# A change to a kernel

A Trainium2 kernel in raw Bass. Each change is traced through the code before it is run; then its result is given, and at the end why.

## The inputs

From the reference program:

~~~python
D_MODEL = 1024
BATCH = 1
SEQ = 1024
DEPTH = 1
GLA_HEADS = 4
GLA_DK = 64
GLA_DV = 128
GLA_QK_WIDTH = GLA_HEADS * GLA_DK
GLA_WIDTH = GLA_HEADS * GLA_DV
GATE_RANK = 16
GATE_NORMALIZER = 16.0
CHUNK = 64
CONV_WIDTH = D_MODEL // 2
CONV_GROUPS = 8
CONV_K = 3
MIX_WIDTH = GLA_WIDTH + CONV_WIDTH
D_FF = int(math.ceil(8 * D_MODEL / 3 / 256) * 256)
NORM_EPS = 1e-6
COL_Q = GLA_QK_WIDTH
COL_K = GLA_QK_WIDTH
COL_V = GLA_WIDTH
COL_G = GLA_WIDTH
COL_A = GATE_RANK
COL_CB = CONV_WIDTH
COL_CC = CONV_WIDTH
COL_CH = CONV_WIDTH
IN_COLS = COL_Q + COL_K + COL_V + COL_G + COL_A + COL_CB + COL_CC + COL_CH
CHUNK_2 = 128
A_WIDTH = D_MODEL
A_GROUPS = 8
A_GROUP_DIM = A_WIDTH // A_GROUPS
N_HEADS = 16
HEAD_DIM = 64
B_WIDTH = N_HEADS * HEAD_DIM
DILATED_PATTERNS = ((128, 1), (512, 4), (2048, 16))
BLOCK = 128
N_BRANCHES = 2
EPS = 1e-6
NEG_INF = -1e30
IN_COLS_2 = 3 * A_WIDTH + 4 * B_WIDTH + N_BRANCHES * D_MODEL
_drawn_inputs = setup_inputs
def setup_inputs(seed=0):
    out = dict(first_inputs(seed))
    for name, value in second_inputs(seed + 1).items():
        if name != "x":
            out[name + "_2"] = value
    return out
def setup_inputs(seed=0):
    import zlib
    import numpy as np
    out = dict(_drawn_inputs(seed))
    spreads = {}
    factors = {'b_gate': 8.0,
     'gla_norm_g': 6.447,
     'norm2_g': 4.673,
     'norm_f_g': 2.711,
     'b_s_2': 8.289,
     'g_v_2': 24.472}
    for name, (base, spread) in spreads.items():
        noise = np.random.default_rng([zlib.crc32(name.encode()), seed]).standard_normal(out[name].shape)
        drawn = base * np.exp(spread * noise) if base else spread * noise
        out[name] = __import__('jax').numpy.asarray(drawn.astype(out[name].dtype))
    for name, factor in factors.items():
        out[name] = (out[name] * factor).astype(out[name].dtype)
    return out
~~~

## The kernel

This version passes the check below. Parts that the changes do not touch are left out, as marked.

~~~python
import concourse.bass as bass
from concourse import mybir
from contextlib import ExitStack
import numpy as np
P = 128
D = 1024
S = 1024
KT = D // P
HALF = 512
EPS = 1e-6
GLA_HEADS, DK, DV, CHUNK, RANK = 4, 64, 128, 64, 16
NCH = S // CHUNK
NBLK = S // P
D_FF = 2816
HEADS, DH = 16, 64
PAIRS = HEADS // 2
U_A = 0
U_Q, U_K, U_V, U_G = 1, 3, 5, 9
U_CONV = 13
U_OUT = 25
FFN = [(33, 8, 49), (57, 8, 73), (81, 6, 93)]
U_AV = 101
U_QKV = 109
U_AU = 133
U_ATT = 141
U_PA, U_PB, U_WO = 173, 181, 189
UNITS = 197
V_G1, V_BG, V_GN, V_CW, V_G2, V_GF, V_H2, V_GV, V_FIN, V_SL = 0, 8, 10, 11, 23, 31, 39, 47, 55, 63
VECS = V_SL + HEADS
class Unit:
    def __init__(self, c, reg=None, a=0):
        self.c, self.reg, self.a = c, reg, a
    def plus(self, n):
        return Unit(self.c + n, self.reg, self.a)
    @property
    def slot(self):
        return self.c % 2
    def count(self, n=0):
        return self.c + n if self.reg is None else self.reg * self.a + (self.c + n)
    def turn(self, scale, n):
        k = scale * (self.c // 2 + n)
        return k if self.reg is None else self.reg * (scale * self.a // 2) + k
class Pair:
    def __init__(self, off, reg=None):
        self.off, self.reg = off, reg
    def count(self, per, k):
        k += per * self.off
        return k if self.reg is None else self.reg * per + k
    def unit(self, m):
        c = U_ATT + 4 * self.off + m
        return Unit(c) if self.reg is None else Unit(c, self.reg, 4)
    def index(self, per=1, k=0):
        return self.count(per, k)
    def before(self):
        return Pair(self.off - 1, self.reg)
def after(pair, m):
    return (pair, 1) if m == 1 else (Pair(pair.off + 1, pair.reg), 0)
def steps_before(m):
    return 12 * (m // 2) + 4 * (m % 2)
def chunks_of(m):
    sb = m % 2
    return [(i, c, min(HALF, (i + 1) * P - c)) for i in range(4 * sb, 4 * sb + 4)
            for c in range(0, (i + 1) * P, HALF)]
PE_STEPS = [
# ... lines 65 to 67 left out
PE_STEPS = [x.split("/") for x in PE_STEPS]
ACT_STEPS = [
# ... lines 70 to 72 left out
DVE_STEPS = [
# ... lines 74 to 76 left out
PE_REST = "t0 t1//o0 t2//o1 t3//o2 t4//o3 t5//o4 t6//o5 t7//o6//o7//".split("/")
REST = "X0 O p0 X1 p1 w z X2 p2 X3 p3 X4 p4 X5 p5 X6 p6 X7 p7"
def steps(text, before=True, done=True, head=True, first=True):
    for x in text.split():
        kind, n = x[0], int(x[1:] or 0)
        if not ((kind in "topwlzamd" and not before) or (kind in "Oy" and not done)
                or (kind in "bqk" and not head) or (kind == "v" and not first)):
            yield kind, n
AT_Z = 3
AT_TURN = {6: (0, 1, 2, 3), 7: (4, 5, 6, 7), 8: (8, 9), 9: (10, 11)}
AT_KV = (10, 11)
AT_SCORES = (12, 14, 16, 18)
AT_O = (13, 15, 17, 19)
AT_NORM = (14, 16, 18, 20)
ENDED_BY_DVE, ENDED_BY_ACT = (0, 1, 2, 4, 5, 7), (3, 6)
AT_SILU = 12
AT_SPLIT = {21: (0, 1, 2), 22: (3, 4), 23: (5, 6), 24: (7,)}
GD_ALL = 14
def two_blocks(nc, xT, weights, vecs, gate_up, mix_w, mix_b, dist, logm, ident, out):
    f32, f32r = mybir.dt.float32, mybir.dt.float32r
    ALU = mybir.AluOpType
    ACT = mybir.ActivationFunctionType
    ctx = ExitStack()
    with ctx:
        at = {}
        top = (nc.sbuf_base + 63) // 64 * 64
        def place(name, cols, dt=f32, offset=None, rows=P):
            nonlocal top
            shape = [rows] + (list(cols) if isinstance(cols, (list, tuple)) else [cols])
            size = 4 * int(np.prod(shape[1:]))
            if offset is None:
                offset, top = top, top + (size + 63) // 64 * 64
            at[name] = offset
            return nc.alloc_sbuf_tensor_at(name, shape, dt, offset=offset)
        XH = place("x_hi", [KT, S], f32r)
        XL = place("x_lo", [KT, S], f32r)
        WR = place("w_raw", [2, KT, P])
        WH = place("w_hi", [2, KT, P], f32r)
        WL = place("w_lo", [2, KT, P], f32r)
        VEC = place("vectors", VECS)
        IDN = place("identity", P)
        ONES = place("ones", P)
        R = place("rstd", S)
        RT = place("rstd_tokens", [4, NBLK])
        GG = place("gain_product", KT)
        DEC = place("chunk_decay", [2, NCH])
        STAT = place("softmax_stats", [4, 4])
        WGU = place("gate_up_w", 2 * P, rows=RANK)
        XR = place("residual", [KT, S])
        WK = place("work", [20, S])
        wk, xr = at["work"], at["residual"]
        TMP = 16
        MH = place("m_hi", [8, S], f32r, wk)
        ML = place("m_lo", [8, S], f32r, wk + 8 * 4 * S)
        VTOK = place("gla_v_tokens", [NBLK, GLA_HEADS * DV], f32, xr)
        KS = place("gla_k_s", [2, S], f32, xr + 4 * 4096)
        SC = place("gla_scores", [2, NBLK, P], f32, xr + 4 * 4096)
        KTOK = place("gla_k_tokens", [NBLK, GLA_HEADS * DK], f32, xr + 6 * 4096)
        ST = place("gla_states", [2, NCH, DV], f32, wk + U_V * 4096)
        ZE, ZZ, ZB = ([WK[:, c + j] for j in range(2)] for c in (13, 15, 17))
        RESET, GSQ, GT = WK[:, 19], WK[:, 18], WK[:, 19]
        MIXED = [XR[:, 6], XR[:, 7], WK[:, U_V], WK[:, U_V + 1], WK[:, 13], WK[:, 14], WK[:, 15], WK[:, 19]]
        Q2 = place("att_q", S, f32, xr)
        K2 = place("att_k", S, f32, xr + 4096)
        VT = place("att_v", S, f32, xr + 8192)
        QS = place("att_q_split", S, f32r, xr + 12288)
        KH = place("att_k_hi", S, f32r, xr + 16384)
        KL = place("att_k_lo", S, f32r, xr + 20480)
        VHL = place("att_v_split", [2, NBLK, P], f32r, xr + 24576)
        PB1 = place("att_p_late", [4, S], f32, wk)
        PB0 = place("att_p_early", [4, HALF], f32, wk + 10 * 4096)
        PH = place("att_p_hi", [2, HALF], f32r, wk + 4 * 4096)
        PL = place("att_p_lo", [2, HALF], f32r, wk + 5 * 4096)
        Y = place("att_y", S, f32, wk + 6 * 4096)
        MXL = place("att_mixed", S, f32, wk + 7 * 4096)
        DIST = place("distances", S, f32, wk + 8 * 4096)
        LOGM = place("log_counts", S, f32, wk + 9 * 4096)
        OT = place("att_o_half", HALF, f32, wk + 15 * 4096)
        BH = place("att_bias", S, f32, wk + TMP * 4096)
        SBG = place("att_b_gate", S, f32, wk + 17 * 4096)
        GAB = place("att_gates", [2, S], f32, wk + 18 * 4096)
        WKR = place("work_split", [20, S], f32r, wk)
        MIX_H = [WKR[:, t] for t in (9, 10, 11, 12, 2, 3, 4, 7)]
        MIX_L = [WKR[:, t] for t in (0, 1, U_V, U_V + 1, 13, 14, 15, 19)]
        PBS = [PB0, PB1]
        def psum(name, shape):
            return ctx.enter_context(nc.psum_tensor(name, shape, f32))
        PD = psum("dense", [P, 2, S])
        PA = psum("aux", [P, 4, HALF])
        def dram(name, n):
            return nc.dram_tensor(name, (n, P, S), f32, kind="Internal").ap()
# ... lines 168 to 170 left out
        def sem(name):
            return ctx.enter_context(nc.semaphore(name))
# ... lines 173 to 196 left out
        q_hi, k_hi, q_lo, k_lo, bias = sem("q_hi"), sem("k_hi"), sem("q_lo"), sem("k_lo"), sem("bias")
        vt_tp, v_hi, v_lo = sem("vt_tp"), sem("v_hi"), sem("v_lo")
        s_ready, ttr, ex, rl, pn = sem("s_ready"), sem("ttr"), sem("ex"), sem("rl"), sem("pn")
        t_ready, ph, pl, pv, o_half, yh = (sem(n) for n in ("t_ready", "ph", "pl", "pv", "o_half", "yh"))
        g_act, ya_up, yb_up = sem("gate_act"), sem("ya_up"), sem("yb_up")
# ... lines 202 to 206 left out
        fin, fin_pool, fin_act, outs = sem("fin"), sem("fin_pool"), sem("fin_act"), sem("outs")
        turns = sem("turns")
        def vec(c, n=1):
            return VEC[:, c:c + n]
        def one(t):
            return t.rearrange("p a n -> p (a n)")
        SQ_NORM2, SQ_F, SQ_V, SQ_END = 8, 16, 32, 40
        LD_GA, LD_GB, LD_X = 0, 16, 24
        block = ctx.enter_context(nc.Block())
        def all_stages(engine, stage):
            first, final = Pair(0), Pair(PAIRS - 1)
            stage(first, 0, head=False)
            stage(first, 1, before=(first, 0))
            with engine.Fori(0, PAIRS - 1) as j:
                now, following = Pair(0, j), Pair(1, j)
                stage(now, 2, before=(now, 1), done=(now, 0))
                stage(now, 3, before=(now, 2), done=(now, 1))
                stage(following, 0, before=(now, 3), done=(now, 2))
                stage(following, 1, before=(following, 0), done=(now, 3))
            stage(final, 2, before=(final, 1), done=(final, 0))
            stage(final, 3, before=(final, 2), done=(final, 1), head=False)
        @block.sync
        def _(sp):
            def load(u):
                if u.c >= 2:
                    sp.wait_ge(w_lo, u.count(-1))
                sp.dma_start(WR[:, u.slot].rearrange("p k c -> p (k c)"),
                             weights[u.count()]).then_inc(w_raw[u.slot], 16)
            def loads(c, n):
                if n >= 2:
                    with sp.Fori(0, n // 2) as i:
                        load(Unit(c, i, 2))
                        load(Unit(c + 1, i, 2))
                if n % 2:
                    load(Unit(c + n - 1))
# ... lines 242 to 261 left out
            def load_qk(j, h, first):
                if not first:
                    sp.wait_ge(q_lo, 2 * j + h)
                    sp.wait_ge(k_lo, 2 * j + h)
                for t, sm, c in ((Q2, q_in, 0), (K2, k_in, 1)):
                    src = d_qkv[3 * j + c, h * DH:(h + 1) * DH, :]
                    sp.dma_start(t[0:DH], src).then_inc(sm, 16)
                    sp.dma_start(t[DH:P], src).then_inc(sm, 16)
            def load_v(j, first):
                if not first:
                    sp.wait_ge(vt_tp, 2 * j)
                sp.dma_start(VT[:], d_qkv[3 * j + 2]).then_inc(v_in, 16)
            def load_mixed(j):
                sp.wait_ge(sp_ya, 16 * j + 16)
                sp.dma_start(MXL[:], d_mix[j + 1]).then_inc(mx_in, 16)
# ... lines 277 to 309 left out
            def fetch(src, by, count):
                nonlocal n
                if n >= 2:
                    sp.wait_ge(*used[n - 2])
                used.append((by, count))
                sp.dma_start(WK[:, TMP + n % 2], src).then_inc(ld[n % 2], 16)
                n += 1
# ... lines 317 to 331 left out
                fetch(d_x[k], evac, U_WO + k + 1)
            for t in range(2):
                tok = slice(t * HALF, (t + 1) * HALF)
                for k in range(KT):
                    if k in ENDED_BY_ACT:
                        sp.wait_ge(fin_act, len(ENDED_BY_ACT) * t + ENDED_BY_ACT.index(k) + 1)
                    else:
                        sp.wait_ge(fin, ENDED_BY_DVE.index(k) + len(ENDED_BY_DVE) * t + 1)
                    sp.dma_start(out[k][:, tok], XR[:, k, tok]).then_inc(outs, 16)
            sp.wait_ge(outs, 16 * 2 * KT)
        @block.gpsimd
        def _(pool):
            def split(u):
                pool.wait_ge(w_hi, u.count(1))
                pool.tensor_tensor(WL[:, u.slot], WR[:, u.slot], WH[:, u.slot].bitcast(f32),
                                   ALU.subtract).then_inc(w_lo, 1)
            def splits(c, n):
                if n >= 2:
                    with pool.Fori(0, n // 2) as i:
                        split(Unit(c, i, 2))
                        split(Unit(c + 1, i, 2))
                if n % 2:
                    split(Unit(c + n - 1))
            pool.memset(ONES[:], 1.0).then_inc(consts, 1)
            for u in range(U_OUT + 2):
                split(Unit(u))
                if u == 3:
                    pool.wait_ge(rs, 1)
                    pool.memset(RESET, 1.0).then_inc(g_const, 1)
                    pool.wait_ge(g_const, 1)
                    pool.memset(RESET.rearrange("p (c t) -> p c t", t=CHUNK)[:, :, 0:1], 0.0).then_inc(g_const, 1)
                if u == 10:
                    pool.wait_ge(g_tp, 4)
                    for s in range(2):
                        pool.memset(SC[:, s], 0.0).then_inc(g_const, 1)
                if u - 2 in AT_SCORES:
                    h = AT_SCORES.index(u - 2)
                    pool.wait_ge(sc_cp, h + 1)
                    pool.affine_select(out=SC[:, h % 2], in_=SC[:, h % 2], compare_op=ALU.is_ge, fill=0.0,
                                       base=0, pattern=[[0, NBLK], [1, P]], channel_multiplier=-1
                                       ).then_inc(sc_sel, 1)
            splits(U_OUT + 2, U_AV + 4 - U_OUT - 2)
            pool.wait_ge(gat_in, 32)
            w3 = WK[:, 10].rearrange("p (g t) -> p g t", t=P)
            pool.affine_select(out=w3, in_=w3, compare_op=ALU.is_ge, fill=0.0, base=0,
                               pattern=[[0, KT], [1, P]], channel_multiplier=-1).then_inc(w_sel, 1)
            splits(U_AV + 4, U_ATT + 2 - U_AV - 4)
            def stage(pair, m, before=None, done=None, head=True):
                if m == 1 and done:
                    gate_y(done[0])
                if before:
                    split(pair.unit(m).plus(1))
                if m == 1:
                    pool.wait_ge(gated, pair.count(2, 1))
                    pool.wait_ge(mx_in, pair.count(16, 16))
                    pool.tensor_tensor(MXL[:], MXL[:], WK[:, 14], ALU.mult).then_inc(ya_up, 1)
            def gate_y(pair):
                pool.wait_ge(yh, pair.count(4, 4))
                pool.wait_ge(gated, pair.count(2, 2))
                pool.tensor_tensor(Y[:], Y[:], SBG[:], ALU.mult).then_inc(yb_up, 1)
            all_stages(pool, stage)
            split(Unit(U_PA + 1))
            gate_y(Pair(PAIRS - 1))
            splits(U_PA + 2, UNITS - U_PA - 2)
            for t in range(2):
                pool.wait_ge(rs, 6 + t)
                for k in ENDED_BY_ACT:
                    dst = XR[:, k, t * HALF:(t + 1) * HALF]
                    pool.tensor_tensor(dst, dst, R[:, t * HALF:(t + 1) * HALF], ALU.mult).then_inc(fin_pool, 1)
        @block.tensor
        def _(pe):
            def unit(u, H=XH, L=XL, nk=KT, ready=None, between=None, half=None):
                pe.wait_ge(w_hi, u.count(1))
                pe.wait_ge(w_lo, u.count(1))
                if u.c >= 2:
                    pe.wait_ge(evac, u.count(-1))
                order = [(t, k) for t in range(2) for k in range(nk)]
                if ready:
                    order = [(t, k) for k in range(nk) for t in range(2)]
                for g, (t, k) in enumerate(order):
                    dst = PD[:, u.slot, t * HALF:(t + 1) * HALF]
                    if ready and t == 0:
                        pe.wait_ge(ready[0], ready[1] + k + 1)
                    tok = slice(t * HALF, (t + 1) * HALF)
                    hi, lo = (H[k][:, tok], L[k][:, tok]) if isinstance(H, list) else (H[:, k, tok], L[:, k, tok])
                    pe.matmul(dst, WH[:, u.slot, k], hi, start=(k == 0), stop=False)
                    pe.matmul(dst, WH[:, u.slot, k], lo, start=False, stop=False)
                    last = pe.matmul(dst, WL[:, u.slot, k], hi, start=False, stop=(k == nk - 1))
                    if t == 1 and k == nk - 1:
                        last.then_inc(mm_done, 1)
                    elif half is not None and k == nk - 1:
                        last.then_inc(half, 1)
                    if between:
                        between(g)
            def units(c, n, **kw):
                if n >= 2:
                    with pe.Fori(0, n // 2) as i:
                        unit(Unit(c, i, 2), **kw)
                        unit(Unit(c + 1, i, 2), **kw)
                if n % 2:
                    unit(Unit(c + n - 1), **kw)
            def token_sums(count, src, bank=0, blocks=range(NBLK)):
                pe.wait_ge(acc, count)
                for b in blocks:
                    last = pe.matmul(PA[:, bank, b:b + 1], src[:, b * P:(b + 1) * P], ONES[:, 0:1],
                                     start=True, stop=True)
                last.then_inc(ss, 1)
            def spread(n, diagonals, bank=0, halves=range(2)):
                pe.wait_ge(dg, n)
                for t in halves:
                    last = pe.matmul(PA[:, bank + t], ONES[:], diagonals[:, t * HALF:(t + 1) * HALF],
                                     start=True, stop=True)
                last.then_inc(spr, 1)
            def beside(**steps):
                return lambda g: [f() for f in steps.get(f"g{g}", ())]
            pe.wait_ge(consts, 1)
            unit(Unit(0), ready=(x_ready, 0))
            def gate_logits():
                pe.wait_ge(tab_in, 32)
                pe.wait_ge(a_there, 1)
                for j in range(2):
                    for t in range(2):
                        last = pe.matmul(PA[:, 2 * j + t], WGU[:, j * P:(j + 1) * P],
                                         WK[0:RANK, 0, t * HALF:(t + 1) * HALF], start=True, stop=True)
                    last.then_inc(z_mm, 1)
# ... lines 457 to 483 left out
            def scores(h):
                rows = slice(h % 2 * DK, (h % 2 + 1) * DK)
                if h == 0:
                    pe.wait_ge(st_c, 2 * (NCH - 1))
                    pe.wait_ge(gd, GD_ALL)
                else:
                    pe.wait_ge(sc_cp, h)
                for b in range(NBLK):
                    tok = slice(b * P, (b + 1) * P)
                    last = pe.matmul(PA[:, b // 4, b % 4 * P:(b % 4 + 1) * P], WK[rows, U_K + h // 2, tok],
                                     WK[rows, U_Q + h // 2, tok], start=True, stop=True)
                last.then_inc(sc_mm, 1)
# ... lines 496 to 509 left out
            def norm_sums(h):
                pe.wait_ge(o_sq, h + 1)
                for t in range(2):
                    last = pe.matmul(PA[:, 2 + t], ONES[:], GSQ[:, t * HALF:(t + 1) * HALF],
                                     start=True, stop=True)
                last.then_inc(o_ss, 1)
# ... lines 516 to 553 left out
            def gating_transposes(g):
                pe.wait_ge(avn, g + 1)
                if g:
                    pe.wait_ge(v_tc, 2 * g)
                for b in range(NBLK):
                    last = pe.transpose(PA[:, b // 4, b % 4 * P:(b % 4 + 1) * P],
                                        WK[:, g, b * P:(b + 1) * P], IDN[:])
                    if b % 4 == 3:
                        last.then_inc(v_tp, 1)
            def mixing(g):
                pe.wait_ge(v_tc, 2 * g + 2)
                if g:
                    pe.wait_ge(mixed, g)
                for b in range(NBLK):
                    last = pe.matmul(PA[:, 2 + b // 4, b % 4 * P:(b % 4 + 1) * P],
                                     WK[:, 8 + g % 2, b * P:(b + 1) * P], WK[:, 10, g * P:(g + 1) * P],
                                     start=True, stop=True)
                last.then_inc(mix_mm, 1)
# ... lines 572 to 578 left out
            def v_transposes(pair, q):
                if q == 0:
                    pe.wait_ge(v_in, pair.count(16, 16))
                for b in range(4):
                    last = pe.transpose(PA[:, q, b * P:(b + 1) * P],
                                        VT[:, (4 * q + b) * P:(4 * q + b + 1) * P], IDN[:])
                last.then_inc(vt_tp, 1)
            def score_chunk(pair, m, n):
                i, c, w = chunks_of(m)[n]
                base, sb = steps_before(m), m % 2
                bank = 0 if sb and n % 2 else 2
                if n == 0 and sb == 0:
# ... lines 591 to 594 left out
                if n >= 1 + sb:
                    pe.wait_ge(ttr, pair.count(24, base + n - sb))
                elif sb and n == 0:
                    pe.wait_ge(ttr, pair.count(24, base))
                dst = PA[:, bank, 0:w]
                pe.matmul(dst, QS[:, i * P:(i + 1) * P], KH[:, c:c + w], start=True, stop=False)
                pe.matmul(dst, QS[:, i * P:(i + 1) * P], KL[:, c:c + w], start=False, stop=True
                          ).then_inc(s_ready, 1)
            def turn_p(pair, m, k):
                base, sb = steps_before(m), m % 2
                bank = k % 2 if sb else 1
                if k == 0:
                    pe.wait_ge(pn, pair.count(16, 4 * m + 4))
                    if m == 0:
                        pe.wait_ge(v_lo, pair.count(2, 2))
                if k >= 1 + sb:
                    pe.wait_ge(pl, pair.count(24, base + k - sb))
                for b in range(max(0, k - 4 * sb), 4):
                    last = pe.transpose(PA[:, bank, b * P:(b + 1) * P], PBS[sb][:, b, k * P:(k + 1) * P],
                                        IDN[:])
                last.then_inc(t_ready, 1)
            def weigh_v(pair, m, k):
                base, sb = steps_before(m), m % 2
                pe.wait_ge(pl, pair.count(24, base + k + 1))
                if k == 0 and (m or pair.reg is not None or pair.off):
                    pe.wait_ge(yh, pair.count(4, m))
                lo = max(0, k - 4 * sb) * P
                dst = PA[:, 3, lo:HALF]
                pe.matmul(dst, VHL[:, m // 2, k], PH[:, k % 2, lo:HALF], start=(k == 0), stop=False)
                pe.matmul(dst, VHL[:, m // 2, k], PL[:, k % 2, lo:HALF], start=False,
                          stop=(k == 4 * sb + 3)).then_inc(pv, 1)
            def stage(pair, m, before=None, **have):
                def between(g):
                    for kind, n in steps(PE_STEPS[m % 2][g], before=bool(before), first=m == 0):
                        if kind == "s":
                            score_chunk(pair, m, n)
                        elif kind == "t":
                            turn_p(*before, n)
                        elif kind == "o":
                            weigh_v(*before, n)
                        else:
                            v_transposes(pair, n)
                unit(pair.unit(m), between=between)
            all_stages(pe, stage)
            def rest(g):
                for kind, k in steps(PE_REST[g + 1]):
                    (turn_p if kind == "t" else weigh_v)(Pair(PAIRS - 1), 3, k)
# ... lines 642 to 648 left out
            def last_sums(t):
                pe.wait_ge(acc, SQ_END + KT - 1)
                pe.wait_ge(sq, SQ_END + KT + t)
                for b in range(4 * t, 4 * t + 4):
                    tok = slice(b * P, (b + 1) * P)
                    pe.matmul(PA[:, 2 * t, b:b + 1], WK[:, 0, tok], ONES[:, 0:1], start=True, stop=False)
                    last = pe.matmul(PA[:, 2 * t, b:b + 1], WK[:, 2 + (KT - 1) % 2, tok], ONES[:, 0:1],
                                     start=False, stop=True)
                last.then_inc(ss, 1)
# ... lines 658 to 663 left out
        def _(act):
            def split(u):
                if u.reg is None and u.c >= UNITS:
                    return
                act.wait_ge(w_raw[u.slot], u.turn(16, 1))
                if u.c >= 2:
                    act.wait_ge(mm_done, u.count(-1))
                act.copy(WH[:, u.slot], WR[:, u.slot]).then_inc(w_hi, 1)
            def splits(c, n):
                if n >= 2:
                    with act.Fori(0, n // 2) as i:
                        split(Unit(c, i, 2))
                        split(Unit(c + 1, i, 2))
                if n % 2:
                    split(Unit(c + n - 1))
            def square(src, n, scale=1.0):
                if n >= 2:
                    act.wait_ge(acc, n - 1)
                act.activation(WK[:, TMP + n % 2], src, ACT.Square, scale=scale).then_inc(sq, 1)
            def root(n, cols=slice(0, NBLK)):
                act.wait_ge(rr, n)
                act.activation(RT[:, n % 4, cols], RT[:, n % 4, cols], ACT.Sqrt).then_inc(rt, 1)
            def rstd(n, dst=R[:], bank=0):
                act.wait_ge(spr, n)
                act.copy(dst, one(PA[:, bank:bank + 2])).then_inc(rs, 1)
# ... lines 689 to 700 left out
            for u in range(1, U_OUT):
# ... lines 702 to 748 left out
                for k in AT_SPLIT.get(u, ()):
# ... lines 750 to 753 left out
                    act.copy(MIX_H[k], MIXED[k]).then_inc(xh, 1)
            def hi_part(k, src, scale=None):
                if scale is None:
                    act.copy(XH[:, k], src).then_inc(xh, 1)
                else:
                    act.activation(XH[:, k], src, ACT.Copy, scale=scale).then_inc(xh, 1)
# ... lines 760 to 799 left out
            def keep(u, t):
                act.wait_ge(evac, u.count(1))
                act.dma_start(d_qkv[u.count(-U_QKV)], WK[:, 12 + t]).then_inc(sp_t[t], 16)
            def keeps(c, n):
                with act.Fori(0, n // 2) as i:
                    for s in range(2):
                        u = Unit(c + s, i, 2)
                        split(u.plus(2))
                        keep(u, s)
# ... lines 809 to 823 left out
            def head_q(pair, h):
                act.wait_ge(q_in, pair.count(64, 32 * h + 32))
                act.activation(QS[:], Q2[:], ACT.Copy, scale=DH ** -0.5).then_inc(q_hi, 1)
            def head_k(pair, h):
                act.wait_ge(k_in, pair.count(64, 32 * h + 32))
                act.copy(KH[:], K2[:]).then_inc(k_hi, 1)
# ... lines 830 to 840 left out
            def exp_block(pair, m, b):
                sb = m % 2
                w = (4 * sb + b + 1) * P
                act.wait_ge(ttr, pair.count(24, steps_before(m) + (b + 1) * (sb + 1)))
                p = PBS[sb][:, b, 0:w]
                act.activation(p, p, ACT.Exp, scale=-1.0, bias=STAT[:, 1, b:b + 1],
                               accum_out=STAT[:, 2, b:b + 1]).then_inc(ex, 1)
            def p_hi(pair, m, k):
                base, sb = steps_before(m), m % 2
                lo = max(0, k - 4 * sb) * P
                bank = k % 2 if sb else 1
                act.wait_ge(t_ready, pair.count(24, base + k + 1))
                if k >= 2:
                    act.wait_ge(pv, pair.count(24, base + k - 1))
                act.copy(PH[:, k % 2, lo:HALF], PA[:, bank, lo:HALF]).then_inc(ph, 1)
            def o_part(pair, m):
                act.wait_ge(pv, pair.count(24, steps_before(m) + 4 + 4 * (m % 2)))
                act.copy(OT[0:DH], PA[DH:P, 3]).then_inc(o_half, 1)
            def gate(pair, m):
                u = pair.unit(m)
                if m >= 2:
                    act.wait_ge(sp_t[m - 2], pair.count(16, 16 * 12))
                dst = (WK[:, 14], SBG[:], GAB[:, 0], GAB[:, 1])[m]
                act.wait_ge(evac, u.count(1))
                act.activation(dst, WK[:, 12 + u.slot], ACT.Tanh, scale=0.5).then_inc(g_act, 1)
            def store(pair, m):
                if m == 0:
                    act.wait_ge(ya_up, pair.count(1, 1))
                    act.dma_start(d_ya[pair.index()], MXL[:]).then_inc(sp_ya, 16)
                elif m >= 2:
                    act.wait_ge(g_act, pair.count(4, m + 1))
                    act.dma_start((d_ga, d_gb)[m - 2][pair.index()], GAB[:, m - 2]).then_inc(sp_t[m - 2], 16)
            def store_y(pair):
                act.wait_ge(yb_up, pair.count(1, 1))
                act.dma_start(d_yb[pair.index()], Y[:]).then_inc(sp_x, 16)
            def stage(pair, m, before=None, done=None, head=True):
                if m == 1 and not done:
                    act.wait_ge(sp_mx, 16 * KT)
                for kind, n in steps(ACT_STEPS[m % 2], bool(before), bool(done), head, m < 2):
# ... lines 880 to 922 left out
            def loaded(n):
                act.wait_ge(ld[n % 2], 16 * (n // 2 + 1))
            def gains(t):
                for i, k in enumerate(ENDED_BY_ACT):
                    dst = XR[:, k, t * HALF:(t + 1) * HALF]
                    act.wait_ge(fin_pool, len(ENDED_BY_ACT) * t + i + 1)
                    act.activation(dst, dst, ACT.Copy, scale=vec(V_FIN + k)).then_inc(fin_act, 1)
# ... lines 930 to 963 left out
        def _(dve):
            def lo_part(k, src, n, scale=None, H=XH, L=XL, made=xh, ready=x_ready):
                dve.wait_ge(made, n)
                if scale is None:
                    dve.tensor_tensor(L[:, k], src, H[:, k].bitcast(f32), ALU.subtract).then_inc(ready, 1)
                else:
                    dve.scalar_tensor_tensor(L[:, k], src, scale, H[:, k].bitcast(f32),
                                             ALU.mult, ALU.subtract).then_inc(ready, 1)
            def add_square(n, first, dst, src=None):
                src = WK[:, TMP + n % 2] if src is None else src
                dve.wait_ge(sq, n + 1)
                if first:
                    dve.tensor_copy(dst, src).then_inc(acc, 1)
                else:
                    dve.wait_ge(acc, n)
                    dve.tensor_tensor(dst, dst, src, ALU.add).then_inc(acc, 1)
            def mean_recip(n, width=D, bank=0, cols=slice(0, NBLK)):
                dst = RT[:, n % 4, cols]
                dve.wait_ge(ss, n)
                chain(dve.tensor_scalar(dst, PA[:, bank, cols], 1.0 / width, EPS, ALU.mult, ALU.add))
                dve.reciprocal(dst, dst).then_inc(rr, 1)
            def diagonals(n, dst, blocks=range(NBLK)):
                dve.wait_ge(rt, n)
                b0, b1 = blocks[0], blocks[-1] + 1
                dve.tensor_tensor(dst[:, b0 * P:b1 * P].rearrange("p (b t) -> p b t", t=P),
                                  IDN[:].unsqueeze(1).to_broadcast([P, b1 - b0, P]),
                                  RT[:, n % 4, b0:b1].unsqueeze(2).to_broadcast([P, b1 - b0, P]),
                                  ALU.mult).then_inc(dg, 1)
            nonlocal_cv = [0]
            def chain(ins):
                nonlocal_cv[0] += 1
                ins.then_inc(cv, 1)
                dve.wait_ge(cv, nonlocal_cv[0])
            def scaled(u, dst):
                dve.wait_ge(mm_done, u.count(1))
                return dve.tensor_tensor(dst, PD[:, u.slot], R[:], ALU.mult).then_inc(evac, 1)
# ... lines 1000 to 1004 left out
            def raw(u):
                dve.wait_ge(mm_done, u + 1)
                dve.tensor_copy(WK[:, u], PD[:, u]).then_inc(evac, 1)
# ... lines 1008 to 1016 left out
            def gla_gates(stage):
                for j in range(2):
                    q, k = WK[:, U_Q + j], WK[:, U_K + j]
                    E, Z, B = ZE[j], ZZ[j], ZB[j]
# ... lines 1021 to 1034 left out
            def gla_decays():
                dve.wait_ge(z_abs, 2)
                for j in range(2):
                    dve.tensor_scalar(ZZ[j], one(PA[:, 2 * j:2 * j + 2]), vec(V_BG + j), None, ALU.add
                                      ).then_inc(z_add, 1)
                for j in range(2):
# ... lines 1041 to 1047 left out
            def gla_states(j):
                chain(dve.memset(ST[:, j, 0], 0.0))
                for c in range(NCH - 1):
                    if c % 8 == 0:
                        dve.wait_ge(kv_mm, 2 * j + c // 8 + 1)
                    if c:
                        dve.wait_ge(st_c, (NCH - 1) * j + c)
                    half, blk = c % 2, c // 2
                    dve.scalar_tensor_tensor(ST[:, j, c + 1], ST[:, j, c], DEC[:, j, c:c + 1],
                                             PA[:, 2 * half + blk // 4, blk % 4 * DV:(blk % 4 + 1) * DV],
                                             ALU.mult, ALU.add).then_inc(st_c, 1)
            def gla_scores(h):
                dve.wait_ge(sc_mm, h + 1)
                dve.wait_ge(g_const, 4)
                if h >= 2:
                    dve.wait_ge(o_mm, h - 1)
                ps = PA[:, 0:2].rearrange("p a (b t) -> p (a b) t", t=P)
                for half in range(2):
                    rows = slice(half * CHUNK, (half + 1) * CHUNK)
                    last = dve.tensor_copy(SC[rows, h % 2, :, rows], ps[rows, :, rows])
                last.then_inc(sc_cp, 1)
            def gla_norm(h):
                dve.wait_ge(o_ss, h + 1)
                if h:
                    dve.wait_ge(g_out, h)
                dve.tensor_scalar(GT, one(PA[:, 2:4]), 1.0 / DV, EPS, ALU.mult, ALU.add).then_inc(o_rd, 1)
            def gla_gate(h):
                O = MIXED[h]
                dve.wait_ge(o_rd, h + 1)
                dve.reciprocal(GT, GT).then_inc(o_rr, 1)
                dve.wait_ge(g_silu, GLA_HEADS)
                chain(dve.tensor_tensor(O, O, WK[:, U_G + h], ALU.mult))
                dve.wait_ge(o_rs, h + 1)
                dve.scalar_tensor_tensor(O, O, vec(V_GN), GT, ALU.mult, ALU.mult).then_inc(g_out, 1)
            for u in range(U_OUT):
                T, A = WK[:, TMP], WK[:, TMP + 1]
# ... lines 1084 to 1092 left out
                elif part == 1:
                    O = MIXED[4 + c]
# ... lines 1095 to 1099 left out
                    w = [vec(V_CW + 3 * c + t) for t in range(3)]
                    chain(dve.tensor_scalar(O, A, w[2], None, ALU.mult))
                    chain(dve.scalar_tensor_tensor(O[:, 1:S], A[:, 0:S - 1], w[1], O[:, 1:S], ALU.mult, ALU.add))
                    chain(dve.scalar_tensor_tensor(O[:, 2:S], A[:, 0:S - 2], w[0], O[:, 2:S], ALU.mult, ALU.add))
                else:
                    O = MIXED[4 + c]
# ... lines 1106 to 1124 left out
            def add_to_residual(u, k):
                dve.wait_ge(mm_done, u.count(1))
                dve.tensor_tensor(XR[:, k], PD[:, u.slot], XR[:, k], ALU.add).then_inc(evac, 1)
# ... lines 1128 to 1162 left out
            V, U = RT[:, 0], RT[:, 3]
            dve.wait_ge(ss, 4)
            dve.wait_ge(rr, 3)
            chain(dve.scalar_tensor_tensor(V, PA[:, 2, 0:NBLK], 1.0 / D, U, ALU.mult, ALU.mult))
            chain(dve.tensor_scalar(V, V, EPS, None, ALU.add))
            chain(dve.reciprocal(V, V))
            chain(dve.tensor_tensor(V, V, U, ALU.mult))
            dve.sem_inc(rr, 1)
            diagonals(3, WK[:, 8])
            diagonals(4, WK[:, TMP + 3])
# ... lines 1173 to 1180 left out
            def keep(u, first=False):
                if not first:
                    dve.wait_ge(sp_t[u.slot ^ 1], (u.plus(-U_QKV)).turn(16, 0))
                scaled(u, WK[:, 12 + (u.slot ^ 1)])
# ... lines 1185 to 1187 left out
            RV = WK[:, TMP + 3]
# ... lines 1189 to 1194 left out
                dve.scalar_tensor_tensor(WK[:, g], WK[:, g], vec(V_GV + g), RV, ALU.mult, ALU.mult
                                         ).then_inc(avn, 1)
            for k in range(2):
                keep(Unit(U_QKV + 4 + k))
            for g in range(KT):
                keep(Unit(U_QKV + 6 + g))
                dve.wait_ge(mix_mm, g + 1)
                dve.tensor_tensor(WK[:, g].rearrange("p (b t) -> p b t", t=P),
                                  PA[:, 2:4].rearrange("p a (b t) -> p (a b) t", t=P),
                                  WK[:, 11, g * P:(g + 1) * P].unsqueeze(1).to_broadcast([P, NBLK, P]),
                                  ALU.add).then_inc(mixed, 1)
            with dve.Fori(0, (18 - KT) // 2) as i:
                for s in range(2):
                    keep(Unit(U_QKV + 6 + KT + s, i, 2))
            def head_bias(pair, h):
                dve.scalar_tensor_tensor(BH[:], DIST[:], VEC[:, bass.ds(pair.index(2, V_SL + h), 1)],
                                         LOGM[:], ALU.mult, ALU.add).then_inc(bias, 1)
            def head_q(pair, h):
                dve.wait_ge(q_hi, pair.count(2, h + 1))
                dve.scalar_tensor_tensor(QS[DH:P], Q2[DH:P], DH ** -0.5, QS[DH:P].bitcast(f32),
                                         ALU.mult, ALU.subtract).then_inc(q_lo, 1)
            def head_k(pair, h):
                dve.wait_ge(k_hi, pair.count(2, h + 1))
                dve.tensor_tensor(KL[:], K2[:], KH[:].bitcast(f32), ALU.subtract).then_inc(k_lo, 1)
            for s in range(2):
                dve.wait_ge(sp_t[s], 16 * 12)
            for k in range(KT):
                if k >= 2:
                    dve.wait_ge(au_g, k - 1)
                scaled(Unit(U_AU + k), WK[:, 12 + k % 2])
                dve.wait_ge(au_g, k + 1)
                dve.wait_ge(mixed, KT)
                dve.tensor_tensor(WK[:, k], WK[:, k], WK[:, 14 + k % 2], ALU.mult).then_inc(mx_upd, 1)
                if k == 4:
                    dve.wait_ge(tab_in, 64)
                    head_bias(Pair(0), 0)
                    head_q(Pair(0), 0)
                    head_k(Pair(0), 0)
            def biased(pair, m, n):
                i, c0, w = chunks_of(m)[n]
                base, sb = steps_before(m), m % 2
                b, c = i - 4 * sb, c0 // HALF
                bank = 0 if sb and n % 2 else 2
                if n == 0 and sb == 0:
                    dve.wait_ge(bias, pair.count(2, m // 2 + 1))
                    dve.sem_inc(turns, 1)
                if c:
                    dve.wait_ge(ttr, pair.count(24, base + n))
                dve.wait_ge(s_ready, pair.count(24, base + n + 1))
                dve.sem_inc(turns, 1)
                u0 = S - P - i * P + c0
                dve.tensor_tensor_reduce(
                    out=PBS[sb][:, b, c0:c0 + w], in0=PA[:, bank, 0:w], in1=BH[:, u0:u0 + w],
                    scale=-1.0, scalar=(STAT[:, 0, b:b + 1] if c else 3.0e38), op0=ALU.add, op1=ALU.min,
                    accum_out=STAT[:, (1 if c == sb else 0), b:b + 1]).then_inc(ttr, 1)
            def normed(pair, m, b):
                sb = m % 2
                p = PBS[sb][:, b, 0:(4 * sb + b + 1) * P]
                n = pair.count(16, 4 * m + b + 1)
                dve.wait_ge(ex, n)
                dve.reciprocal(STAT[:, 3, b:b + 1], STAT[:, 2, b:b + 1]).then_inc(rl, 1)
                dve.wait_ge(rl, n)
                dve.tensor_scalar(p, p, STAT[:, 3, b:b + 1], None, ALU.mult).then_inc(pn, 1)
            def p_lo(pair, m, k):
                base, sb = steps_before(m), m % 2
                lo = max(0, k - 4 * sb) * P
                bank = k % 2 if sb else 1
                dve.wait_ge(ph, pair.count(24, base + k + 1))
                dve.tensor_tensor(PL[:, k % 2, lo:HALF], PA[:, bank, lo:HALF],
                                  PH[:, k % 2, lo:HALF].bitcast(f32), ALU.subtract).then_inc(pl, 1)
            def o_out(pair, m):
                h, sb = m // 2, m % 2
                dve.wait_ge(o_half, pair.count(4, m + 1))
                if m == 0:
                    dve.wait_ge(sp_x, pair.count(16, 16 * KT))
                dve.tensor_tensor(Y[h * DH:(h + 1) * DH, sb * HALF:(sb + 1) * HALF], PA[0:DH, 3],
                                  OT[0:DH], ALU.add).then_inc(yh, 1)
            def gate(pair, m):
                if m < 2:
                    T = (WK[:, 14], SBG[:])[m]
                    dve.wait_ge(g_act, pair.count(4, m + 1))
                    dve.scalar_tensor_tensor(T, T, 1.0, WK[:, 12 + pair.unit(m).slot], ALU.add, ALU.mult
                                             ).then_inc(gated, 1)
            def stage(pair, m, before=None, done=None, head=True):
                if m == 1 and not done:
                    dve.wait_ge(sp_mx, 16 * KT)
                for kind, n in steps(DVE_STEPS[m % 2], bool(before), bool(done), head, m < 2):
                    if kind == "r":
                        biased(pair, m, n)
                    elif kind == "n":
                        normed(pair, m, n)
                    elif kind == "l":
                        p_lo(*before, n)
                    elif kind == "O":
                        o_out(*done)
                    elif kind == "b":
                        head_bias(*after(pair, m))
                    elif kind == "q":
                        head_q(*after(pair, m))
                    elif kind == "k":
                        head_k(pair, m // 2)
                    elif kind == "z":
                        u = before[0].unit(before[1])
                        if before[1] >= 2:
                            dve.wait_ge(g_act, before[0].count(4, before[1] - 1))
                        scaled(u, WK[:, 12 + u.slot])
                    elif kind == "m":
                        gate(*before)
                    elif kind == "v" and m == 1:
                        dve.wait_ge(v_hi, pair.count(2, n + 1))
                        blk = VHL[:, :, 4 * n:4 * n + 4].rearrange("p h b d -> p b h d")
                        dve.tensor_tensor(blk[:, :, :, DH:P],
                                          PA[:, n].rearrange("p (b h d) -> p b h d", h=2, d=DH),
                                          blk[:, :, :, 0:DH].bitcast(f32), ALU.subtract).then_inc(v_lo, 1)
            all_stages(dve, stage)
            final = Pair(PAIRS - 1)
            for kind, k in steps(REST):
                if kind == "O":
                    o_out(final, 2)
                elif kind == "p":
                    p_lo(final, 3, k)
                elif kind == "z":
                    dve.wait_ge(g_act, final.count(4, 2))
                    scaled(final.unit(3), WK[:, 12 + final.unit(3).slot])
                elif kind == "X":
                    lo_part(k, XR[:, k % 3], 32 + k + 1, 0.5)
            o_out(final, 3)
            def loaded(n):
                dve.wait_ge(ld[n % 2], 16 * (n // 2 + 1))
                return WK[:, TMP + n % 2]
            for k in range(KT):
                n = LD_GA + 2 * k + 1
                u = Unit(U_PA + k)
                dve.wait_ge(mm_done, u.c + 1)
                src = loaded(n - 1)
                dve.scalar_tensor_tensor(XR[:, k], src, 1.0, PD[:, u.slot], ALU.add, ALU.mult
                                         ).then_inc(evac, 1)
                lo_part(k, WK[:, TMP + n % 2], 22 + k + 1, 0.5, H=MH, L=ML, made=mh, ready=m_ready)
            for k in range(KT):
                u = Unit(U_PB + k)
                src = loaded(LD_GB + k)
                dve.wait_ge(mm_done, u.c + 1)
                T = WK[:, TMP + 2]
                dve.scalar_tensor_tensor(T, src, 1.0, PD[:, u.slot], ALU.add, ALU.mult).then_inc(evac, 1)
                dve.wait_ge(evac, u.c + 1)
                dve.tensor_tensor(XR[:, k], XR[:, k], T, ALU.add).then_inc(m1, 1)
                dve.wait_ge(m1, k + 1)
                lo_part(k, XR[:, k], 40 + k + 1, 0.5)
            for k in range(KT):
                u = Unit(U_WO + k)
                src = loaded(LD_X + k)
                if k < KT - 1:
                    dve.wait_ge(mm_done, u.c + 1)
                    dve.tensor_tensor(XR[:, k], PD[:, u.slot], src, ALU.add).then_inc(evac, 1)
                    add_square(SQ_END + k, k == 0, WK[:, 0], WK[:, 2 + k % 2])
            def ended(t, tiles):
                tok = slice(t * HALF, (t + 1) * HALF)
                for k in tiles:
                    dve.scalar_tensor_tensor(XR[:, k, tok], XR[:, k, tok], vec(V_FIN + k), R[:, tok],
                                             ALU.mult, ALU.mult).then_inc(fin, 1)
# ... lines 1355 to 1371 left out
def kernel(**inputs):
# ... lines 1373 to 1375 left out
    def columns(w):
        k, n = w.shape
        t = w.reshape(k // P, P, n // P, P).transpose(2, 1, 0, 3)
        if k < D:
            t = np.concatenate([t, np.zeros((n // P, P, (D - k) // P, P), w.dtype)], axis=2)
        return t.reshape(n // P, P, KT * P)
# ... lines 1382 to 1399 left out
    def tall(x):
        return x.reshape(-1, P).T
    slopes = -np.exp2(-8.0 * np.arange(1, HEADS + 1) / HEADS).astype(np.float32)
    cw = f["conv_w"][0].reshape(3, 4, P).transpose(2, 1, 0).reshape(P, 12)
    vecs = np.concatenate([tall(f["norm1_g"]), tall(f["b_gate"]), tall(f["gla_norm_g"]), cw, tall(f["norm2_g"]),
                           tall(f["norm_f_g"]), tall(f["g_norm_2"]), tall(f["g_v_2"]), tall(f["g_final_2"]),
                           np.broadcast_to(slopes, (P, HEADS))], axis=1)
    d = np.arange(P)[:, None] + (S - P) - np.arange(S)[None, :]
    count = sum(((d % r == 0) & (d <= w)).astype(np.float64) for w, r in ((128, 1), (512, 4), (2048, 16)))
    count = count * (d >= 0)
# ... lines 1410 to 1419 left out
    aps = [nc.dram_tensor(k, v.shape, mybir.dt.from_np(v.dtype), kind="ExternalInput").ap()
           for k, v in arrays.items()]
    out = nc.dram_tensor("out", (KT, P, S), mybir.dt.float32, kind="ExternalOutput").ap()
# ... lines 1423 to 1426 left out
~~~

## The check

Each version is built for the chip and then run in the instruction-level simulator with its race detector on. The run must end, and the outputs must be finite and agree with the reference within bounds. A version can fail by a data race, a semaphore race, a deadlock, NaN or inf, wrong values, a read of memory that it has not written, or a refusal by the build. The simulator fills memory that was never written with NaN and refuses most reads of bytes that still belong to an earlier tile.

## Change 1, to the kernel above

~~~diff
--- before.py
+++ after.py
@@ -385,6 +385,11 @@
                     pool.wait_ge(gated, pair.count(2, 1))
                     pool.wait_ge(mx_in, pair.count(16, 16))
                     pool.tensor_tensor(MXL[:], MXL[:], WK[:, 14], ALU.mult).then_inc(ya_up, 1)
+                for b in range(4):
+                    p = PBS[m % 2][:, b, 0:(4 * (m % 2) + b + 1) * P]
+                    pool.wait_ge(rl, pair.count(16, 4 * m + b + 1))
+                    pool.sem_inc(turns, 1)
+                    pool.tensor_scalar(p, p, STAT[:, 3, b:b + 1], None, ALU.mult).then_inc(pn, 1)
             def gate_y(pair):
                 pool.wait_ge(yh, pair.count(4, 4))
                 pool.wait_ge(gated, pair.count(2, 2))
@@ -1248,13 +1253,11 @@
                     scale=-1.0, scalar=(STAT[:, 0, b:b + 1] if c else 3.0e38), op0=ALU.add, op1=ALU.min,
                     accum_out=STAT[:, (1 if c == sb else 0), b:b + 1]).then_inc(ttr, 1)
             def normed(pair, m, b):
-                sb = m % 2
-                p = PBS[sb][:, b, 0:(4 * sb + b + 1) * P]
                 n = pair.count(16, 4 * m + b + 1)
                 dve.wait_ge(ex, n)
+                if m or pair.reg is not None or pair.off:
+                    dve.wait_ge(pn, pair.count(16, 4 * m + b - 3))
                 dve.reciprocal(STAT[:, 3, b:b + 1], STAT[:, 2, b:b + 1]).then_inc(rl, 1)
-                dve.wait_ge(rl, n)
-                dve.tensor_scalar(p, p, STAT[:, 3, b:b + 1], None, ALU.mult).then_inc(pn, 1)
             def p_lo(pair, m, k):
                 base, sb = steps_before(m), m % 2
                 lo = max(0, k - 4 * sb) * P
@@ -1288,6 +1291,8 @@
                     elif kind == "O":
                         o_out(*done)
                     elif kind == "b":
+                        dve.wait_ge(ttr, pair.count(24, steps_before(m) + 8))
+                        dve.sem_inc(turns, 1)
                         head_bias(*after(pair, m))
                     elif kind == "q":
                         head_q(*after(pair, m))
~~~

### Trace

1. The diff, hunk by hunk.
- Pool `stage`: after the split and the `m == 1` gating, four in-place `tensor_scalar` instructions on `PBS[m % 2]`. Each waits on `rl`, increments `turns`, reads `STAT[:, 3, b]` and increments `pn`.
- DVE `normed`: the multiply and the DVE wait on `rl` go. A wait on `pn` appears before the reciprocal, except for first pair, m=0.
- DVE kind `b`: a wait on `ttr` and an increment of `turns` now precede `head_bias`.

2. Is the moved multiply legal on the Pool engine? `PBS` is PB0 or PB1, both placed in the SBUF work area, and STAT is also SBUF. No PSUM operand appears. The instruction has one tensor input and a [P,1] fp32 scalar. Each core reads and writes its own partitions, so the in-place form crosses no cores. Widths for m=0 are 128, 256, 384, 512. For m=1 they are 640, 768, 896, 1024, which equal `(4 * sb + b + 1) * P` in the removed line. PB0 holds 512 columns per block and PB1 1024. The operand is in bounds.

3. Do the `rl` counts match? The DVE increments `rl` once per `normed`. First pair, m=0: values 1..4, and Pool waits for 1..4. Pair 0, m=3: `count(16, 13..16)`. `Pair(1, j)` at j=0, m=0 gives 16*0 + 16 + b + 1 = 17..20, following 16. Pair 7, m=3, b=3: 16*7+16=128. There are 8*16 reciprocals. Pool is the sole new waiter and the DVE the sole incrementer; the counts agree.

4. Is p complete when Pool multiplies it? `exp_block` writes p and STAT 2 and increments `ex`. `normed` waits `ex` for n, then increments `rl`. Pool waits for that same n. The chain ACT, DVE, Pool therefore covers both p and the reciprocal.

5. Can the reciprocal overwrite STAT 3 before Pool has read it? The reciprocal of (m, b) waits `pn >= 4m+b-3`. For m=1, b=0 that is 1, the increment of Pool's multiply (0, 0). For `Pair(1, j)`, m=0, b=0 at j=0, it is 16-3=13, the multiply (3, 0) of pair 0. Negative values cannot arise: the only case below 1 is the first pair at m=0, which is skipped and has no earlier reader. The slot is protected in each trip.

6. Is the consumer still ordered? `turn_p` waits `pn` for `count(16, 4 * m + 4)` at k=0. All four multiplies must have incremented for that count, so completed writes precede the transposes. All increments of `pn` now come from Pool; the DVE no longer has one, so no mixed producers can meet the wait.

7. Who next writes PBS[sb]? `biased` of m+2, on the DVE. It waits `s_ready` from `score_chunk` of stage m+2, while `turn_p` of m runs in PE stage m+1, its earlier `pn` wait included. The Trainium skill's PE page says MATMULs start and complete in program order, so that `s_ready` implies the transposes and Pool's multiplies are finished. Moving the write off the DVE leaves this chain in place, and it orders the write before `biased`.

8. What did the removed DVE wait on `rl` also protect? STAT 2 is read by reciprocal (m, b) and rewritten by `exp_block` (m+1, b). That exp waits a `ttr` increment from stage m+1, issued on the DVE behind the reciprocal. The Trainium skill's PSUM page calls the VectorE queue strict FIFO, and its VectorE page says the next op does not start until the pipe empties. That page warns about a read after a write with no semaphore; here the earlier access is a read of SBUF and the later writer is on ACT behind a completion increment. `gla_scores` likewise attaches one increment to the later of two copies. So STAT 2 is closed by `ttr`, with slight reliance on in-order completion.

9. Can the new `ttr` wait at kind `b` hang? `after` makes sense only at m=1 and m=3, so `b` sits in odd stages. `steps_before(1) + 8` is 4+8=12, and for m=3 it is 16+8=24. An odd stage has four rows of two chunks, 8 increments, so the wait covers every read of BH in that stage. It hangs only if `b` stands before the last `r` of the list. DVE_STEPS is left out. But in such a placement `head_bias` would replace BH for the next head while chunks of the present head were still to read it, giving wrong values in the kernel that passes. So `b` follows the last `r`; the wait is met by instructions already issued. It also orders the BH rewrite after its reads.

10. Does Pool's longer stage make a cycle? Pool stage m: split of unit(m)+1, gating at m=1, then norms of m. PE unit(m+1) needs that split's `w_lo`, issued before the norms. PE stage m runs `score_chunk` of m and `turn_p` of m-1, hence needs `pn` of m-1. The DVE in stage m waits `pn` of m-1 and, through `ph`, the same transposes. None of these waits for a norm of m, while the norms of m wait for `rl` of m. The dependency runs one stage forward.

11. The m=1 trip is tighter. `gate_y(done[0])` waits `yh` of pair j, m=3, supplied by `O` in DVE stage 1 of the following pair. The gating waits `gated` from kind `m`, also DVE stage 1, and `mx_in`. The DVE's own stage-1 `normed` waits for `pn` of stage 0 and for none later, which Pool performs before reaching `gate_y`. ACT's `store` and `store_y` need `ya_up` and `yb_up`, both issued before the stage-1 norms. For `mx_in`, `load_mixed(j)` needs `sp_ya` of the earlier pair, already stored. The exact ACT list is left out, but the printed functions need no same-stage `pn`. No cycle closes.

12. Start and end. `splits(U_AV + 4, ...)` gives U_ATT and U_ATT+1 before stage (0, 0), so PE can run stages 0 and 1. In the last stage Pool splits unit+1 = U_PA, then multiplies (7, 3), then splits U_PA+1. Of the two splits PE's U_PA needs only the first; the `rest` work receives `pn` = 128. Neither end starves.

13. Is `turns` hazardous? It is now incremented by Pool and DVE. No printed line waits on it; left-out lines cannot be checked. With no waiter its value decides nothing. Added waits sit next to their users, as elsewhere.

14. Does DVE/Pool port sharing matter? The Trainium skill describes an exclusive lock held for one instruction, which costs time and cannot form a semaphore cycle.

15. Weighing: no fault found. The riskiest new access is Pool's in-place write of PBS. It is closed by `rl` before, by `pn` for the transposes, and by the PE-ordered `s_ready` for the next `biased`. The STAT 3 reuse is closed by `4 * m + b - 3`. Remaining doubt lies in the hidden step lists. The forecast is that the version passes.

Verdict before the run: it passes the check (chance of passing: 83 in 100).

### Result

The version passed the check. It also gave the right result on a Trainium2 chip.

## Why change 1 passed

A near version failed with a data race:

~~~text
RaceCondition: Single-core race (core 0)
WRITE(att_bias_88) without proper synchronization with prior op READ(att_bias_88) which is DVE instruction #439, but this WRITE is only synchronized with DVE instructions through #438.
[cut]
~~~

From that version to this one:

~~~diff
--- before.py
+++ after.py
@@ -1292,4 +1292,6 @@
                         o_out(*done)
                     elif kind == "b":
+                        dve.wait_ge(ttr, pair.count(24, steps_before(m) + 8))
+                        dve.sem_inc(turns, 1)
                         head_bias(*after(pair, m))
                     elif kind == "q":
~~~

The easiest place to break is the rewrite of `BH` (`att_bias`) by `head_bias`. `biased` reads `in1=BH[:, u0:u0 + w]`, and `head_bias` then overwrites `BH` for the next head on the same engine.

In the passing kernel, `dve.wait_ge(rl, n)` in `normed` made the DVE wait on its own reciprocal. Likely one such reciprocal stood between the last `biased` and `head_bias`, so that wait also covered the earlier reads. The exact place is in DVE_STEPS, which is left out. Once the multiply moved to Pool, that wait went too. The new `pn` wait names a multiply four blocks back.

The near version shows the loss: the WRITE of `att_bias_88` was synchronized with DVE instructions only through #438, while the read was #439. The two versions differ only in `dve.wait_ge(ttr, pair.count(24, steps_before(m) + 8))` and the `turns` increment. An odd stage has 8 chunks, so the targets are 4+8=12 at m=1 and 16+8=24 at m=3, which is every `biased` of the stage. Likely #439 is the last of them.

The deciding rule comes from the message: queue order alone does not order a DVE write behind a DVE read. For the multiply itself, `rl`, `pn` and `s_ready` order p and `STAT[:, 3]`.

The trace in hindsight. Step 9 decided it: it counted 12 and 24 and added that the wait "also orders the BH rewrite after its reads". It treated the wait mainly as a possible hang, and never tied it to the removed `rl` wait. Step 8 asked what that wait had protected and followed only STAT 2.

Step 8 also gives half of the page's rule in "the next op does not start until the pipe empties": the VectorE page adds that a next op that is not held starts earlier.

The recounts of steps 2, 3, 5 and 12 hold. Steps 9, 11 and 13 rested partly on left-out lists or lines. The pass settles, for the simulator, their doubts about a hang and about `turns`; the chip run separately gave the right result.

To carry over. When work moves off an engine and its wait on that engine's own semaphore goes with it, list every earlier read that this wait also covered, such as `BH` here, and check that the next writer of those bytes on the same engine still waits for the last read.
